# A change to a kernel

A Trainium2 kernel in raw Bass. Each change is traced through the code before it is run; then its result is given, and at the end why.

## The inputs

From the reference program:

~~~python
D_MODEL = 2048
BATCH = 1
SEQ = 128
DEPTH = 2
DEC_BATCH = 1
DEC_SEQ = 128
PAST_LEN = 128
GRID_W = 64
HEAD_DIM = 128
H_A = 6
H_B = 6
KV_B = 2
REP_B = H_B // KV_B
G_C = 4
C_GROUP = 128
W_A = H_A * HEAD_DIM
W_B = H_B * HEAD_DIM
W_C = G_C * C_GROUP
MIX_WIDTH = W_A + W_B + W_C
NA_ROWS = 8
NA_COLS = 16
WIN = 128
BLK = 128
CHUNK = 128
D_FF = -(-8 * D_MODEL // (3 * 256)) * 256
N_MOD = 6
ROPE_BASE = 10000.0
NORM_EPS = 1e-6
ATTN_SCALE = HEAD_DIM ** -0.5
Q_A = 0
K_A = Q_A + W_A
V_A = K_A + W_A
Q_B = V_A + W_A
K_B = Q_B + W_B
V_B = K_B + KV_B * HEAD_DIM
U_C = V_B + KV_B * HEAD_DIM
V_C = U_C + W_C
IN_WIDTH = V_C + W_C
kernel_name = 'hybrid_prefix_diffusion_step'
_drawn_inputs = setup_inputs
def setup_inputs(seed: int = 0) -> dict:
    key = jax.random.key(seed)
    ks = jax.random.split(key, 26)
    def nrm(k, shape, s):
        return jax.random.normal(k, shape, jnp.float32) * s
    D = D_MODEL
    return {
        'x_prompt': nrm(ks[0], (BATCH, SEQ, D), 1.0),
        'x_sample': nrm(ks[1], (DEC_BATCH, DEC_SEQ, D), 1.0),
        'cache_a_k': nrm(ks[2], (DEC_BATCH, DEPTH, H_A, PAST_LEN, HEAD_DIM), 1.0),
        'cache_a_v': nrm(ks[3], (DEC_BATCH, DEPTH, H_A, PAST_LEN, HEAD_DIM), 1.0),
        'cache_b_k': nrm(ks[4], (DEC_BATCH, DEPTH, KV_B, PAST_LEN, HEAD_DIM), 1.0),
        'cache_b_v': nrm(ks[5], (DEC_BATCH, DEPTH, KV_B, PAST_LEN, HEAD_DIM), 1.0),
        'c': nrm(ks[6], (DEC_BATCH, D), 1.0),
        'c_ctx': nrm(ks[7], (D,), 1.0),
        'mod_w': nrm(ks[8], (DEPTH, D, N_MOD * D), 0.5 * D ** -0.5),
        'mod_b': nrm(ks[9], (DEPTH, N_MOD * D), 0.02),
        'norm_mix_pre': 1.0 + nrm(ks[10], (DEPTH, D), 0.05),
        'norm_mix_post': 1.0 + nrm(ks[11], (DEPTH, D), 0.05),
        'norm_ffn_pre': 1.0 + nrm(ks[12], (DEPTH, D), 0.05),
        'norm_ffn_post': 1.0 + nrm(ks[13], (DEPTH, D), 0.05),
        'w_in': nrm(ks[14], (DEPTH, D, IN_WIDTH), D ** -0.5),
        'w_out': nrm(ks[15], (DEPTH, MIX_WIDTH, D), MIX_WIDTH ** -0.5),
        'rpb_a': nrm(ks[16], (DEPTH, H_A, 2 * NA_ROWS - 1, 2 * NA_COLS - 1), 0.3),
        'sink_b': nrm(ks[17], (DEPTH, KV_B, REP_B), 1.0),
        'gmlp_ln_g': 1.0 + nrm(ks[18], (DEPTH, W_C), 0.05),
        'gmlp_ln_b': nrm(ks[19], (DEPTH, W_C), 0.02),
        'gmlp_w': nrm(ks[20], (DEPTH, G_C, CHUNK, CHUNK), CHUNK ** -0.5),
        'gmlp_b': 1.0 + nrm(ks[21], (DEPTH, G_C, CHUNK), 0.1),
        'w_gate': nrm(ks[22], (DEPTH, D, D_FF), D ** -0.5),
        'w_up': nrm(ks[23], (DEPTH, D, D_FF), D ** -0.5),
        'w_down': nrm(ks[24], (DEPTH, D_FF, D), D_FF ** -0.5),
    }
def setup_inputs(seed=0):
    import zlib
    import numpy as np
    out = dict(_drawn_inputs(seed))
    spreads = {}
    factors = {'norm_mix_post': 2.707,
     'norm_ffn_post': 2.92,
     'rpb_a': 5.05,
     'sink_b': 8.0,
     'gmlp_ln_g': 4.256,
     'gmlp_ln_b': 8.0,
     'cache_b_k': 2.89}
    for name, (base, spread) in spreads.items():
        noise = np.random.default_rng([zlib.crc32(name.encode()), seed]).standard_normal(out[name].shape)
        drawn = base * np.exp(spread * noise) if base else spread * noise
        out[name] = __import__('jax').numpy.asarray(drawn.astype(out[name].dtype))
    for name, factor in factors.items():
        out[name] = (out[name] * factor).astype(out[name].dtype)
    return out
~~~

## The kernel

This version passes the check below. Parts that the changes do not touch are left out, as marked.

~~~python
from contextlib import ExitStack
import numpy as np
import concourse.bass as bass
from concourse import mybir
F32 = mybir.dt.float32
F32R = mybir.dt.float32r
ALU = mybir.AluOpType
ACT = mybir.ActivationFunctionType
AX_X = mybir.AxisListType.X
P = 128
D = 2048
KD = D // P
DEPTH = 2
CH = 512
ND = D // CH
# ... lines 16 to 24 left out
NMODC = 6 * D // CH
# ... lines 26 to 29 left out
KB = 2
UNIT = KD // KB
RING = 4
# ... lines 33 to 37 left out
MOD_INIT = 2 * ND
# ... lines 39 to 46 left out
        return [(s, b) for b in range(ND) for s in range(2)]
    return [(s, b) for s in range(2) for b in range(ND)]
TURN_AT = {((0,), 2): (2,), ((0,), 6): (3,), ((0,), 12): (4,), ((0,), 14): (5,), ((1,), 2): (6,), ((1,), 6): (7,)}
def scaled_by_act(l, which, i):
    return i % 2 == 1 if l == which == 0 else i != 2
# ... lines 52 to 64 stand in the diff
def last_use(g):
    return g - RING if g - RING not in EXTRA else g - 2 * RING
MOD_PE = [2, 3, 4, 10]
MOD_DVE = [5, 6, 7, 8, 9, 11]
MPIECES = 2 * KD
FFN_PIECE = [104, 472]
DVE_SPAN = 252
def dve_piece_at(v, i):
# ... lines 73 to 76 left out
    return FFN_PIECE[0] + 7 + DVE_SPAN * (MPIECES * MOD_DVE.index(v) + i) // (4 * MPIECES - 1)
# ... lines 78 to 80 left out
MOD_FETCH = {g - 3: e for g, e in DVE_PIECES.items()}
# ... lines 82 to 85 left out
def dve_op(v, i, s=0):
    return (MOD_DVE.index(v) * MPIECES + i) * 2 + s
APART_BURSTS = (2, 4)
ATT_BURST = [1, 0]
def apart_halves(v):
    l = v // 6
    return [2 * first_chunk(v) + ATT_BURST[l] + i for i in APART_BURSTS] if v in (3, 10) else []
def apart(m, j):
    h = 2 * m + j // 4
    for v in MOD_PE:
        if h in apart_halves(v):
            return v // 6, apart_halves(v).index(h)
    return None
def first_chunk(v):
    return MOD_INIT + ND * MOD_PE.index(v)
def ring_piece(m=None, j=0, v=None, i=0):
    if v is None and m < HALVED:
        return UNIT * (j // 4) + 4 * m + j % 4
    if v is None:
        h = 2 * m + j // 4
        return (m * UNIT + j + MPIECES * sum(d < vector_of(m) for d in MOD_DVE)
                - 4 * sum(a < h for w in MOD_PE for a in apart_halves(w)) - SHARED_PIECES * (vector_of(m) > SHARED))
# ... lines 108 to 114 stand in the diff
OWN = [*range(0, 12), *range(16, 20), *range(28, 32)]
START_END = 16 + 4 * 21
def idle_turn(q):
# ... lines 118 to 126 stand in the diff
    s += [("turn_ck", 0), ("turn_ck", 1), ("score", 0), ("top", 0), ("exp", 0), ("bias",), ("sinks",), ("turn", 1, 2)]
    s += [("turn_ws",), ("score", 1), ("burst", 1), ("top", 1), ("turn", 1, 4), ("turn", 1, 1), ("turn", 1, 3), ("exp", 1), ("soft", 0)]
    s += [("turn", 1, 0), ("turn_p", 0), ("burst", 2), ("soft", 1), ("mix", 0), ("norm_v", 0), ("keep", 0), ("turn_p", 1)]
    s += [("score", 2), ("top", 2), ("burst", 3), ("mix", 1), ("keep", 1), ("exp", 2), ("score", 3), ("top", 3), ("soft", 2)]
    s += [("gate_c", 0), ("exp", 3), ("gate",), ("burst", 4), ("lift", 0), ("turn_p", 2), ("mix", 2), ("norm_v", 1), ("soft", 3)]
    s += [("burst", 5), ("turn_p", 3), ("turn_c", 0), ("keep", 2), ("keep_c", 0), ("gate_c", 1), ("mix", 3), ("lift", 1)]
    s += [("turn_c", 1), ("burst", 6), ("keep", 3), ("keep_c", 1)]
# ... lines 134 to 137 left out
BANKS_OF = {"top": "score", "exp": "score", "keep": "mix", "lift": "gate_c", "keep_c": "turn_c"}
def mod_ends(m):
    return m < MOD_INIT or m % ND == ND - 1
def mod_tail_of(m):
    return m + HALVED if m < MOD_INIT else vector_tail(vector_of(m))
def vector_tail(v):
    return MOD_INIT + v - 2 + HALVED
# ... lines 145 to 157 left out
START_BURSTS = [QUARTER * n + r for n, rs in enumerate(((7, 9, 11, 13), (1, 4, 7, 10, 13, 16), (1, 4, 7, 10, 13, 16), (1, 4, 7, 9, 13)))
                for r in rs]
START_MOD = {g: (2 + i // 2, range(4 * (i % 2), 4 * (i % 2) + 4)) for i, g in enumerate(START_BURSTS)}
START_FETCH = {3: (0, range(4, 8)), 4: (1, range(4, 6)), 5: (1, range(6, 8))}
for i, g in enumerate(START_BURSTS):
    first = (6, 8, 10, 12)[i] if i < 4 else START_BURSTS[i - 2] + 6
    START_FETCH.update({first + h: (START_MOD[g][0], START_MOD[g][1][2 * h:2 * h + 2]) for h in range(2)})
START_ENDS = {g: mod_tail_of(m) for g, (m, js) in START_MOD.items() if js[0] and (m < MOD_INIT or m == MOD_INIT + ND - 1)}
START_MOD.update({g: (m, range(4, 8)) for g, m in START_HALVES.items()})
START_ENDS.update({g: HALVED + m for g, m in START_HALVES.items()})
# ... lines 168 to 176 left out
class Plan:
    def __init__(self):
        self.unit, self.mod, self.use = 0, 0, dict.fromkeys(BANKS, 0)
        self.fills, self.fill = dict.fromkeys(BANKS, 0), {}
        self.at = {}
# ... lines 182 to 186 left out
        self.mods(MOD_INIT)
        for l in range(DEPTH):
# ... lines 189 to 191 left out
            self.mods(0 if l else MOD_WIN)
# ... lines 193 to 195 left out
            self.attention(l)
# ... lines 197 to 199 left out
            self.mods(MOD_OUT[l])
            self.pre(l, 1)
            for g, (_, n) in enumerate(GROUPS):
# ... lines 203 to 211 left out
        self.at[key] = (self.unit, self.mod, dict(self.use))
    def mods(self, n):
# ... lines 214 to 220 left out
    def take(self, bank):
        self.use[bank] += 1
        self.fills[bank] += 1
        self.fill[(bank, self.use[bank] - 1)] = self.fills[bank]
# ... lines 225 to 236 left out
    def attention(self, l):
        uses, got = [], {}
        self.turn_bank = 0
        for step in attention_steps():
            banks = []
            if step[0] in ("turn", "turn_ck", "turn_ws", "turn_c"):
                banks = [self.turn()]
            elif step[0] == "turn_p":
                banks = [self.turn() for _ in range(2 if step[1] < 2 else 3)]
            elif step[0] == "score":
                banks = [self.acc() for _ in score_banks(step[1])]
            elif step[0] == "mix":
                banks = [self.acc() for _ in range(2)]
            elif step[0] == "gate_c":
                banks = [self.acc()]
            elif step[0] == "gate":
                self.gate(l, 0)
            elif step[0] in BANKS_OF:
# ... lines 255 to 257 left out
        self.mods(ND)
        self.at[(l, "attention")] = uses
def build_program(nc, a):
    plan = Plan()
# ... lines 262 to 266 left out
    with ExitStack() as ctx:
        def sem(name):
            return ctx.enter_context(nc.semaphore(name))
        def sb(name, shape, dt=F32, at=ctx):
            return at.enter_context(nc.sbuf_tensor(name, shape, dt))
        bank = {b: ctx.enter_context(nc.psum_tensor(f"bank_{b}", [P, CH], F32)) for b in BANKS}
        sb("to_1024", [P, 224])
        raw = sb("raw", [P, RING, KB, CH])
        mraw = sb("mraw", [P, RING, KB, CH])
        whi = sb("whi", [P, RING, KB, CH], F32R)
        wlo = sb("wlo", [P, RING, KB, CH], F32R)
        x = sb("x", [P, 2, D])
        with ExitStack() as until_keep:
            spare = sb("spare", [P, KD, 2 * P], F32, until_keep)
        xt_hi = sb("xt_hi", [P, KD, 2 * P], F32R)
        with ExitStack() as until_mix:
            gate_ffn = sb("gate_ffn", [P, 2, D], F32, until_mix)
        xt_lo = sb("xt_lo", [P, KD, 2 * P], F32R)
        ffn = ExitStack()
        with ExitStack() as until_ffn:
            gate_mix = sb("gate_mix", [P, 2, D], F32, until_ffn)
        ht_hi = sb("ht_hi", [P, KD, 2 * P], F32R, ffn)
        with ExitStack() as until_acc:
            w_acc = sb("w_acc", [P, 4, KB, CH], F32R, until_acc)
        acc = sb("acc", [P, 2, 2, 2 * CH], F32, ffn)
        with ExitStack() as until_ht:
            shared_raw = sb("shared_raw", [P, 4, KB, CH], F32, until_ht)
        ht_lo = sb("ht_lo", [P, KD, 2 * P], F32R, ffn)
        f = sb("f", [P, 2, D], F32, ffn)
        with ExitStack() as until_hid:
            w_hid = sb("w_hid", [P, 2, KB, CH], F32R, until_hid)
# ... lines 298 to 315 left out
        silu_c = sb("silu_c", [P, 2, KD])
        cond = sb("cond", [P, KD * 2 + 32])
# ... lines 318 to 320 left out
        shift = sb("shift", [P, KD, 2])
        scal = sb("scal", [P, KD, 2])
        gatev = sb("gatev", [P, 2, KD])
        gate_t = sb("gate_t", [2 * KD, P])
# ... lines 325 to 349 left out
        rpb_rows = nc.dram_tensor("rpb_rows", [GRID, DEPTH * NH * 3, PADW], F32, kind="Internal").ap()
        gate_rows = nc.dram_tensor("gate_rows", [DEPTH * 2, 2 * KD, P], F32, kind="Internal").ap()
        filled = {b: sem(f"filled_{b}") for b in BANKS}
        freed = {b: sem(f"freed_{b}") for b in BANKS}
        raw_landed = [sem(f"raw_landed_{i}") for i in range(RING)]
        mraw_landed = [sem(f"mraw_landed_{i}") for i in range(RING)]
        first_landed = [sem(f"first_landed_{i}") for i in range(len(OWN))]
        part_scaled = [sem(f"part_scaled_{s}") for s in range(2)]
        idle_landed = [sem(f"idle_landed_{i}") for i in range(4)]
        apart_landed = [sem(f"apart_landed_{i}") for i in range(4)]
        mod_used = sem("mod_used")
# ... lines 361 to 366 stand in the diff
        lo_ready = sem("lo_ready")
        w_used = sem("w_used")
        half_done = sem("half_done")
        c_loaded = sem("c_loaded")
        const_loaded = sem("const_loaded")
# ... lines 372 to 408 left out
        def weights(g):
            if g not in EXTRA:
                return whi[:, g % RING], wlo[:, g % RING]
# ... lines 412 to 419 left out
        def place_free(engine, g):
            if g in EXTRA:
                if EXTRA[g] in ((1, 2), (1, 3)):
                    engine.wait_ge(acc_read, MOD_DVE.index(8) + 1)
            elif g >= RING:
                engine.wait_ge(w_used, last_use(g) + 1)
        def vec(v, l):
            c = (v * DEPTH + l) * KD
            return vcols[:, c:c + KD].unsqueeze(2).broadcast_to([P, KD, 2])
        def mod_b(l, v):
            c = P * (1 + l) + v * KD
            return vcols[:, c:c + KD].unsqueeze(2).broadcast_to([P, KD, 2])
        def mod_t(l, v):
            c = (l * 6 + v) * KD * 2
            return modt[:, c:c + KD * 2].rearrange("p (t c) -> p t c", c=2)
# ... lines 435 to 442 left out
        def mod_place(q):
            if idle_turn(q) is not None:
                return qkt[:, 8 * (q % 4):8 * (q % 4) + 8, :].rearrange("p (t h) c -> p t (h c)", t=KB) if q % 4 < 2 else (hid, sil)[q % 4 - 2][:]
            if q not in OWN:
                return mraw[:, q % RING]
            if q == 30:
                return f[:, :, 0:CH]
            if q >= 16:
                q -= 12 if q == 31 else 0
                hi = spare[:].rearrange("p k t -> p (k t)")
                lo = gate_ffn[:].rearrange("p s d -> p (s d)")
                t = (hi, lo)[q % 2][:, (12 if q in (28, 29) else 4 + 4 * (q // 2 % 2)) * 2 * P:][:, 0:KB * CH]
            elif q >= 10:
                t = (hid, sil)[q - 10][:].rearrange("p s n -> p (s n)")
            elif q >= 8:
                t = qkt[:, 8 * (q - 8):8 * (q - 7), :].rearrange("p h c -> p (h c)")
            else:
                t = z[:, q // 4, q % 4 * KB * CH + 4 * P:][:, 0:KB * CH]
            return t.rearrange("p (t n) -> p t n", n=CH // 2 if q < 16 else CH)
        def apart_place(n, j):
            hi = spare[:].rearrange("p k t -> p (k t)")
            lo = gate_ffn[:].rearrange("p s d -> p (s d)")
            early = (hi, 6 * 2 * P), (lo, 6 * 2 * P)
# ... lines 466 to 471 stand in the diff
            if q in OWN:
# ... lines 473 to 483 stand in the diff
        def z_read(engine, l, last=0):
            for b in ("A0", "A1", "B0", "B1"):
                engine.wait_ge(freed[b], plan.at[(l, "att")][2][b] + 1 - last)
        def z_complete(engine, l):
            z_read(engine, l)
        def z_but_two(engine, l):
            z_read(engine, l, 1)
# ... lines 491 to 502 left out
        def _(sp):
            def mod_room(q):
                if q < 20 or 28 <= q < 31:
                    return
                q = ring_before(q)
                for v in MOD_DVE:
                    i = q - ring_piece(v=v)
                    if 0 <= i < MPIECES:
                        return sp.wait_ge(acc_step, dve_op(v, i, 1) + 1)
                sp.wait_ge(mod_used, PE_AT[q] + 1)
            def mod_piece(q, lv, k, n):
                src = a["mod_w"][lv, k * P:(k + 1) * P, n:n + KB * CH].rearrange("p (t n) -> p t n", n=CH)
                mod_room(q)
                sp.dma_start(mod_place(q), src).then_inc(mod_landed(q), 16)
            def apart_piece(m, j, k, col):
                l, n = apart(m, j)
                if n == 0:
                    sp.wait_ge(w_used, (plan.at[(l, "win")][0] + W_INC) * UNIT if l else QUARTER * ND)
                else:
                    sp.wait_ge(mod_used, 4 * (apart_halves(vector_of(m))[0] + 1))
                    for step, banks in plan.at[(l, "attention")]:
                        if step[0] == "turn" and step[1] == 1:
                            sp.wait_ge(filled[banks[0][0]], plan.fill[banks[0]])
# ... lines 526 to 539 stand in the diff
                if not (isinstance(u, int) and u * UNIT + ph < RING):
                    sp.wait_ge(lo_ready, u * UNIT + (ph - RING + 1))
                sp.dma_start(raw[:, ph % RING], src.rearrange("(t p) n -> p t n", p=P)).then_inc(
                    raw_landed[ph % RING], 16)
                if u * UNIT + ph in MOD_FETCH:
                    v, i = MOD_FETCH[u * UNIT + ph]
                    mod_piece(ring_piece(v=v, i=i), v // 6, i % KD, v % 6 * D + i // KD * KB * CH)
            def chunk(u, w, row0, col, pieces=UNIT, ph=0):
                for j in range(pieces):
                    piece(u, ph + j, w[row0 + j * KB * P:row0 + (j + 1) * KB * P, bass.ds(col, CH)])
            def mod_chunk(m, l, js=range(UNIT), col=None):
                for j in js:
                    q = ring_piece(m, j)
                    if m < MOD_INIT:
                        k, n, w = (j * KB * P, col * CH, CH) if m >= HALVED else (j % 4 * 4 * P, col * CH + j // 4 * (CH // 2), CH // 2)
                        src = a["mod_w"][l, k:k + KB * CH // w * P, n:n + w]
                        mod_room(q)
                        to = mod_place(q) if q in OWN or m >= HALVED else mraw[:, q % RING].rearrange("p t (h n) -> p (t h) n", n=w)
                        sp.dma_start(to, src.rearrange("(t p) n -> p t n", p=P)).then_inc(mod_landed(q), 16)
                    else:
                        lv, v = divmod(vector_of(m), 6)
                        if apart(m, j):
                            apart_piece(m, j, ND * (m % ND) + j // 2, v * D + j % 2 * KB * CH)
                            continue
                        mod_piece(q, lv, ND * (m % ND) + j // 2, v * D + j % 2 * KB * CH)
            def both(u, w, col, m=0, l=0, behind={}, js=range(UNIT)):
                for j in js:
                    piece(u, j, w[j * KB * P:(j + 1) * KB * P, bass.ds(col, CH)])
                    if j in behind:
                        mod_chunk(m, l, behind[j])
            def first_unit(u, w, col):
                both(u, w, col, js=range(LEAD))
            def both_rest(u, w, col, m, l):
                for j in range(LEAD):
                    mod_chunk(m, l, LOAD_FIRST.get(j, []))
                both(u, w, col, m, l, LOAD_FIRST, range(LEAD, UNIT))
            def start_load(q):
                _, c, j = start_piece(q)
                piece(0, q, a["w_in"][0, j * KB * P:(j + 1) * KB * P, c * CH:(c + 1) * CH])
            for s in range(2):
                sp.dma_start(x[:, s, :], xin[s]).then_inc(x_loaded, 16)
            mod_chunk(0, 0, range(0, 4), start_chunk(0))
            start_load(0)
            mod_chunk(1, 0, range(0, 4), start_chunk(1))
            for q in range(1, ND * QUARTER):
                start_load(q)
                if q in START_FETCH:
                    m, js = START_FETCH[q]
                    mod_chunk(m, 0, js, start_chunk(m))
            for l in range(DEPTH):
                if l:
                    u, _, _ = plan.at[(l, "win")]
                    w = a["w_in"][l]
                    both(u, w, 0, js=range(LEAD, UNIT))
# ... lines 594 to 597 left out
                for i in range(7):
                    if i == 1 - l:
                        first_unit(u, w, 0)
                    mi, js = att_burst(l, i)
                    mod_chunk(m - ND + mi, l, js)
                    if i == 3:
                        both(u, w, 0, js=range(LEAD, UNIT - LATER))
                mi, js = OUT_MODS[l][min(OUT_MODS[l])]
# ... lines 606 to 623 stand in the diff
                    both(u, a["w_gate"][l], c0 * CH, js=range(0 if g else LEAD, UNIT))
                    for i in range(0, n - 1):
                        chunk(i * 2 + (u + 1), a["w_up"][l], 0, i * CH + c0 * CH)
                        chunk(i * 2 + (u + 2), a["w_gate"][l], 0, i * CH + (c0 + 1) * CH)
                    chunk(u + 2 * n - 1, a["w_up"][l], 0, (c0 + n - 1) * CH)
# ... lines 629 to 637 left out
            sp.wait_ge(kv_stored, 16 * 4 * DEPTH)
            for s in range(2):
                for n in range(ND):
                    c = slice(n * CH, (n + 1) * CH)
                    sp.wait_ge(x_new, 16 * DEPTH - 8 + ND * s + n + 1)
                    sp.dma_start(xout[s][:, c], x[:, s, c]).then_inc(x_stored, 16)
            sp.wait_ge(x_stored, 16 * 2 * ND)
        @block.gpsimd
        def _(pool):
# ... lines 647 to 651 left out
            def load(dst, src, s):
                pool.dma_start(dst, src).then_inc(s, 16)
# ... lines 654 to 658 left out
            for v, name in enumerate(["norm_mix_pre", "norm_mix_post", "norm_ffn_pre", "norm_ffn_post"]):
# ... lines 660 to 664 left out
            def power(src, dst, s_in, n_in, s_out):
                pool.wait_ge(s_in, n_in)
                pool.tensor_tensor(dst, src, minus_half[:, 0:dst.shape[-1]], ALU.pow).then_inc(s_out, 1)
# ... lines 668 to 673 left out
            def gate_load(l, which):
                rows = gate_rows[2 * l + which].rearrange("(s k) c -> s (k c)", s=2)
                for s in range(2):
                    load(gate_at[which][:, s, :], rows[s:s + 1, :].broadcast_to([P, D]), gate_loaded)
            def edge_powers(l, which):
                k = 1 + 4 * edge_of(l, which)
                if last_edge(l, which):
                    for s in range(2):
                        power(ms[:, s:s + 1], rstd[:, s:s + 1], ms_ready, k + s + 1, rstd_ready)
                    return
# ... lines 684 to 689 stand in the diff
            pool.wait_ge(pad_cleared, 16)
            load(rpb_pad[:, GRID - 16:GRID + 15].rearrange("(g r) c -> g r c", r=3),
                 a["rpb_a"].rearrange("l h r c -> (l h) r c")[:, 6:9, :], pad_filled)
            pool.wait_ge(pad_filled, 16)
# ... lines 694 to 698 left out
            for l in range(DEPTH):
# ... lines 700 to 710 left out
                for qr in range(2):
                    for kr in range(2):
                        first = (l * NH * 3 + kr - qr + 1) * PADW + GRID - 1
                        src = bass.AP(rpb_rows.tensor, first,
                                      [[DEPTH * NH * 3 * PADW - 1, GRID], [3 * PADW, NH], [1, GRID]])
                        load(bias[qr * GRID:(qr + 1) * GRID, :, kr * GRID:(kr + 1) * GRID], src, att_loaded)
                z_but_two(pool, l)
                if l:
                    pool.wait_ge(acc_read, MOD_DVE.index(9) + 1)
# ... lines 720 to 740 left out
                for step, banks in plan.at[(l, "attention")]:
                    if step in (("mix", 0), ("mix", 1)):
                        for b, i in banks:
                            pool.wait_ge(filled[b], plan.fill[(b, i)])
# ... lines 745 to 750 stand in the diff
                    copy_rows(l + 1)
                pool.wait_ge(w_used, plan.at[(l, "down", 2)][0] * UNIT)
                gate_load(l, 1)
                edge_powers(l, 1)
        @block.tensor
        def _(pe):
# ... lines 757 to 760 left out
            def dense(u, pair, i, hi, lo, nk=KD, ph=0, ready=None, m=None, behind={}, first=0, last=0):
                free(pair + "0", i)
                free(pair + "1", i)
                n = nk // KB
                for js in (range(first), range(first, n - last), range(n - last, n)):
                    together = js.start == first and js.stop == n - last
                    for streams in [(0, 1)] if together else [(0,), (1,)]:
                        for j in js:
                            if streams[0] == 0:
                                pe.wait_ge(lo_ready, u * UNIT + (ph + j + 1))
                            for kb in range(KB):
                                k = j * KB + kb
# ... lines 773 to 776 left out
                                if last and j == n - 1:
                                    mm.then_inc(half_done, 1)
                                continue
                            mm.then_inc(w_used, 1)
                            if j in behind:
# ... lines 782 to 788 stand in the diff
                                       acc[:, c // 2, s, c % 2 * CH:(c % 2 + 1) * CH], start=False, stop=(s == 1))
                mm.then_inc(mod_used, SHARED_PIECES)
            def dve_vector(g):
                if g in MOD_REDUCE:
                    v = MOD_REDUCE[g]
# ... lines 794 to 801 left out
            def products(pair, k, hi, lo, g, kb, nk=KD, first=0, last=None, streams=(0, 1)):
                w_hi, w_lo = weights(g)
                for s in streams:
                    t = slice(s * P, (s + 1) * P)
                    for n, (xs, w) in enumerate([(lo, w_hi), (hi, w_lo), (hi, w_hi)]):
# ... lines 807 to 810 left out
            def start():
# ... lines 812 to 821 left out
                for q in range(ND * QUARTER):
# ... lines 823 to 830 left out
                    for kb in range(KB):
                        mm = products(pair, j * KB + kb, xt_hi, xt_lo, q, kb, first=PARTS[p][0], last=PARTS[p][-1])
# ... lines 833 to 844 left out
            def mod(m, js=range(UNIT)):
                if m >= MOD_INIT:
                    return mod_quarter(m, js)
                for j in js:
                    mraw_ready(pe, ring_piece(m, j))
# ... lines 850 to 852 left out
                    w = mod_place(ring_piece(m, j))
                    for kb in range(KB):
                        k = j * KB + kb
                        g = 32 * (k % 4)
                        mm = pe.matmul(bank["M"][g:g + 32, :], cond[:, 2 * k:2 * k + 32], w[:, kb, :],
                                       start=(k < 4), stop=(k >= KD - 4))
                    mm.then_inc(mod_used, 1)
            def halved_piece(m, j):
                q = ring_piece(m, j)
                w = mod_place(q) if q in OWN else mraw[:, q % RING].rearrange("p t (h n) -> p (t h) n", n=CH // 2)
                for t in range(4):
                    k = 4 * (j % 4) + t
                    mm = pe.matmul(bank["M"][32 * t:32 * t + 32, 0:CH // 2], cond[:, 2 * k:2 * k + 32], w[:, t, :],
                                   start=(k < 4), stop=(k >= KD - 4))
                mm.then_inc(mod_used, 1)
            def mod_quarter(m, js):
                for j in js[::2]:
                    at = apart(m, j)
                    for i in (j, j + 1):
                        if at:
                            pe.wait_ge(apart_landed[i % 4], 16 * (2 * at[0] + at[1] + 1))
                        else:
                            mraw_ready(pe, ring_piece(m, i))
                    k = ND * (m % ND) + j // 2
                    for c in range(ND):
                        w = apart_place(at[1], j + c // 2) if at else mod_place(ring_piece(m, j + c // 2))
                        mm = pe.matmul(bank["M"][32 * c:32 * c + 32, :], cond[:, 2 * k:2 * k + 32], w[:, c % 2, :], start=(k == 0), stop=(k == KD - 1 and vector_of(m) != SHARED))
                        if c % 2:
                            mm.then_inc(mod_used, 1)
            def mod_tail(m):
                if not mod_ends(m):
                    return
                if m == MOD_INIT + ND - 1:
                    pe.wait_ge(ones_ready, 1)
                vector_turn(mod_tail_of(m))
            def vector_turn(i):
# ... lines 889 to 892 left out
                mm.then_inc(filled["T"], 1)
            def turn(b, i, tiles):
                free(b, i)
                for n, t in enumerate(tiles):
                    mm = pe.transpose(bank[b][:, n * P:(n + 1) * P], t, ident[:])
                mm.then_inc(filled[b], 1)
# ... lines 899 to 902 left out
            def pre(l, which):
                done = xt_count(l, which) - 9
                def ready(k, streams):
# ... lines 906 to 910 left out
                    elif k % 4 == 0:
# ... lines 912 to 922 left out
            def gates(l, which):
# ... lines 924 to 926 left out
                pe.matmul(bank[bk][0:2 * KD, 0:P], gatev[:].rearrange("p s k -> p (s k)"), ident[:],
                          start=True, stop=True).then_inc(filled[bk], 1)
            def attention(l):
                got = {}
                z_but_two(pe, l)
                for step, banks in plan.at[(l, "attention")]:
                    kind = step[0]
                    if kind == "burst":
                        mi, js = att_burst(l, step[1])
                        mod(plan.at[(l, "att")][1] + mi, js)
                    elif kind == "gate":
                        gates(l, 0)
                    elif kind == "turn":
# ... lines 940 to 945 left out
                    elif kind == "turn_ck":
# ... lines 947 to 949 left out
                    elif kind == "turn_ws":
                        pe.wait_ge(att_loaded, 16 * N_ATT * (l + 1))
                        turn(*banks[0], [ws[:, g, :] for g in range(GC)])
                    elif kind == "score":
# ... lines 954 to 957 left out
                        for (b, i), heads in zip(banks, score_banks(n)):
                            free(b, i)
                            for j, h in enumerate(heads):
# ... lines 961 to 966 left out
                            mm.then_inc(filled[b], 1)
                    elif kind == "turn_p":
# ... lines 969 to 971 left out
                        for j, (b, i) in enumerate(banks):
                            turn(b, i, blocks[4 * j:4 * j + 4])
                    elif kind == "mix":
# ... lines 975 to 978 left out
                        for (b, i), heads in zip(banks, (range(0, 4), range(4, 6))):
                            free(b, i)
                            for j, h in enumerate(heads):
# ... lines 982 to 984 left out
                                for w, v in enumerate(vs):
                                    mm = pe.matmul(bank[b][:, j * P:(j + 1) * P], v, pt[:, h * (1 + s) + w, :],
                                                   start=(w == 0), stop=(w == s))
                            mm.then_inc(filled[b], 1)
                    elif kind == "gate_c":
# ... lines 990 to 997 left out
                        mm.then_inc(filled[b], 1)
                    elif kind == "turn_c":
# ... lines 1000 to 1007 left out
            pe.transpose(bank["X0"][:, 3 * P:4 * P], vrows[:, 3, :], ident[:]).then_inc(filled["X0"], 1)
# ... lines 1009 to 1012 left out
            mm.then_inc(filled["X1"], 1)
            pe.wait_ge(cond_ready, 1)
            start()
            for l in range(DEPTH):
# ... lines 1017 to 1025 left out
                got = attention(l)
                u, m, use = plan.at[(l, "out")]
                mixed = {0: [("mix", 0), ("mix", 2)], NH: [("mix", 1), ("mix", 3)], 2 * NH: [("turn_c", 0), ("turn_c", 1)]}
                for i in range(ND):
                    at = {q % UNIT: mj for q, mj in OUT_MODS[l].items() if q // UNIT == i}
                    ends = {q % UNIT + 2: mi for q, mi in OUT_ENDS[l].items() if q // UNIT == i}
                    def burst(k, streams):
                        if k % KB == 0 and k // KB - 1 in at:
                            mi, js = at[k // KB - 1]
                            mod(m + mi, js)
                        if l == 0 and k % KB == 0 and i * UNIT + k // KB - 1 == SHARED_REDUCE:
                            shared_reduce()
                        if k % KB == 0 and k // KB in ends:
                            mod_tail(m + ends[k // KB])
# ... lines 1040 to 1046 left out
                for g, (c0, n) in enumerate(GROUPS):
# ... lines 1048 to 1058 left out
                    def hidden_first(k, streams):
                        if k == LAST_TURN * KB:
                            turn_hidden(n - 1)
                        if k == GATE_TURN * KB and g == 1:
# ... lines 1063 to 1080 left out
        def _(act):
            n_sq = [0]
            n_hi = [0]
            def split(u, ph):
                if past_end(u, ph):
                    return
                act.wait_ge(raw_landed[ph % RING], u * (16 * UNIT // RING) + 16 * (ph // RING + 1))
                place_free(act, u * UNIT + ph)
                act.copy(weights(u * UNIT + ph)[0], raw[:, ph % RING]).then_inc(hi_ready, 1)
                if u * UNIT + ph in MOD_ROW:
                    v = MOD_ROW[u * UNIT + ph]
                    act.wait_ge(acc_read, MOD_DVE.index(v) + 1)
                    row(vector_tail(v))
            def fill_of(b, i):
                act.wait_ge(filled[b], plan.fill.get((b, i), i + 1) if isinstance(i, int) else i + 1)
            def square(src, dst):
# ... lines 1097 to 1099 left out
                act.activation(junk[:], src, ACT.Square, accum_out=dst).then_inc(sq_ready, 1)
            def high(dst, src):
                n_hi[0] += 1
                act.copy(dst, src).then_inc(hi_x, 1)
            def mod_row(i):
                if not mod_ends(i):
                    return
                act.wait_ge(mod_used, i * UNIT + UNIT)
                row(mod_tail_of(i))
            def row(i):
                if i:
                    act.wait_ge(filled["T"], i)
                c = slice(0, CH // 2 if i < 2 * HALVED else CH)
                act.copy(mrow[:, c], bank["M"][:, c]).then_inc(mrow_ready, 1)
            def start_row(i):
                act.wait_ge(mod_used, 4 * (i + 1) if i < 2 * HALVED else
                            (i - HALVED) * UNIT + UNIT if i - HALVED < MOD_INIT else (MOD_INIT + ND) * UNIT)
# ... lines 1117 to 1132 left out
            def pre_scale(l, which, i):
# ... lines 1134 to 1139 left out
                if b > 1:
                    act.wait_ge(xt_ready, xt_count(l, which) - 8 + order.index((s, b - 2)) + 1)
# ... lines 1142 to 1231 left out
            def attention(l):
                first_use(ACT.Gelu_apprx_tanh, 2 * l)
                for step, banks in plan.at[(l, "attention")]:
# ... lines 1235 to 1240 left out
                    elif kind in ("turn", "turn_ck", "turn_ws"):
# ... lines 1242 to 1247 left out
                    elif kind == "exp":
# ... lines 1249 to 1254 left out
                        for (b, i), heads in zip(banks, score_banks(n)):
                            for j, h in enumerate(heads):
                                dst = prob[:, n % 2, h, 0:w]
                                src = dst if n == 2 else bank[b][:, j * w:(j + 1) * w]
                                ins = act.activation(dst, src, ACT.Exp, bias=nmax[:, n, h:h + 1],
# ... lines 1260 to 1265 left out
                    elif kind == "turn_p":
                        for j, (b, i) in enumerate(banks):
# ... lines 1268 to 1271 left out
                    elif kind == "keep":
# ... lines 1273 to 1278 left out
                    elif kind == "keep_c":
# ... lines 1280 to 1288 left out
            act.activation(silu_c[:].rearrange("p c t -> p (c t)"), vcols[:, 3 * P:3 * P + 2 * KD],
# ... lines 1290 to 1295 left out
            for l in range(DEPTH):
# ... lines 1297 to 1301 left out
                attention(l)
# ... lines 1303 to 1314 left out
                for g, (c0, n) in enumerate(GROUPS):
# ... lines 1316 to 1322 left out
                    def hidden_high(i):
                        for s in range(2):
                            act.wait_ge(filled[f"X{s}"], i + (use[f"X{s}"] + 1))
# ... lines 1326 to 1337 left out
                    for i in range(ND):
# ... lines 1339 to 1352 left out
                        for s in range(2):
# ... lines 1354 to 1356 left out
                            elif g == 2:
# ... lines 1358 to 1360 left out
        def _(dve):
# ... lines 1362 to 1367 left out
            def split(u, ph):
# ... lines 1369 to 1374 left out
                dve.tensor_tensor(lo, raw[:, ph % RING], hi.bitcast(F32), ALU.subtract).then_inc(lo_ready, 1)
# ... lines 1376 to 1379 left out
            def accumulate(v, i):
                h, k = divmod(i, KD)
                q = ring_piece(v=v, i=i)
                mraw_ready(dve, q)
                w = mraw[:, q % RING].rearrange("p t n -> p (t n)")
                if i == 0 and MOD_DVE.index(v):
                    dve.wait_ge(acc_read, MOD_DVE.index(v))
# ... lines 1387 to 1390 left out
                        ins = dve.tensor_scalar(to, w, c, None, ALU.mult)
                    else:
                        dve.wait_ge(acc_step, dve_op(v, i, s) - 1)
                        ins = dve.scalar_tensor_tensor(out=to, in0=w, scalar=c, in1=to, op0=ALU.mult, op1=ALU.add)
                    ins.then_inc(acc_step, 1)
# ... lines 1396 to 1403 stand in the diff
                    to = acc[:, h, s, :]
                    if n < 2:
                        ins = dve.tensor_scalar(to, w, c, None, ALU.mult)
                    else:
                        dve.wait_ge(shared_step, 2 * n + s - 3)
                        ins = dve.scalar_tensor_tensor(out=to, in0=w, scalar=c, in1=to, op0=ALU.mult, op1=ALU.add)
                    ins.then_inc(shared_step, 1)
            def fill_of(b, i):
                dve.wait_ge(filled[b], plan.fill.get((b, i), i + 1) if isinstance(i, int) else i + 1)
            def mod_cols(i):
                if not mod_ends(i):
                    return
                vector_cols(vector_of(i))
            def start_cols(i):
                if i == vector_tail(2):
                    return vector_cols(2)
                dve.wait_ge(filled["T"], i + 1)
# ... lines 1421 to 1423 left out
                src = bank["T"][:, 0:n * P].rearrange("p (t g q) -> p t q g", t=n, g=4)[:, :, 0:2, :]
                dve.tensor_reduce(dst, src, AX_X, ALU.add).then_inc(freed["T"], 1)
            def vector_cols(v):
                dve.wait_ge(filled["T"], vector_tail(v) + 1)
                dst = modt[:, v * KD * 2:(v + 1) * KD * 2].rearrange("p (c t s) -> p c t s", c=ND, s=2)
                src = bank["T"][:].rearrange("p (t c q) -> p c t q", t=4, c=ND)[:, :, :, 0:2]
                dve.tensor_copy(dst, src).then_inc(freed["T"], 1)
            def mean_square(sums, n_sq, c=slice(0, 2)):
                dve.wait_ge(sq_ready, n_sq)
                link(dve.tensor_reduce(msum[:, c], sums[:, c], AX_X, ALU.add))
                dve.tensor_scalar(ms[:, c], msum[:, c], 1.0 / D, EPS, ALU.mult, ALU.add).then_inc(ms_ready, 1)
            def low(dst, src, hi, s_out):
                n_hi[0] += 1
                dve.wait_ge(hi_x, n_hi[0])
                dve.tensor_tensor(dst, src, hi.bitcast(F32), ALU.subtract).then_inc(s_out, 1)
            def norm_vectors(l, which, ks=slice(0, KD), m=None):
# ... lines 1440 to 1450 left out
            def pre_scale(l, which, i):
# ... lines 1452 to 1457 left out
                if b > 1:
                    dve.wait_ge(xt_ready, xt_count(l, which) - 8 + order.index((s, b - 2)) + 1)
# ... lines 1460 to 1468 left out
            def turnover(l, which, u, ph, pieces, split):
                now, end = edge_of(l, which), last_edge(l, which)
                sq, rs = sq_count(l, which), 1 + 4 * now
                c = slice((ND - 1) * CH, D)
# ... lines 1473 to 1586 left out
            def gates(l, which):
# ... lines 1588 to 1591 left out
                dve.tensor_copy(gate_t[:], bank[bk][0:2 * KD, 0:P]).then_inc(freed[bk], 1)
# ... lines 1593 to 1607 left out
            def attention(l):
                for step, banks in plan.at[(l, "attention")]:
# ... lines 1610 to 1612 left out
                    elif kind == "bias":
# ... lines 1614 to 1618 left out
                    elif kind == "gate":
                        gates(l, 0)
                    elif kind in ("turn", "turn_ck", "turn_ws"):
# ... lines 1622 to 1627 left out
                    elif kind == "top":
# ... lines 1629 to 1654 left out
                    elif kind == "soft":
# ... lines 1656 to 1665 left out
                    elif kind == "turn_p":
                        for j, (b, i) in enumerate(banks):
# ... lines 1668 to 1671 left out
                    elif kind == "keep":
# ... lines 1673 to 1678 left out
                    elif kind == "norm_v":
# ... lines 1680 to 1711 left out
            for b in BANKS:
                dve.memset(clear[:, BANKS.index(b):BANKS.index(b) + 1], 0.0).then_inc(freed[b], 1)
# ... lines 1714 to 1724 left out
            for l in range(DEPTH):
# ... lines 1726 to 1755 left out
                for g, (c0, n) in enumerate(GROUPS):
                    u, _, use = plan.at[(l, "up", g)]
                    def multiply(u, i):
                        dve.wait_ge(w_used, u * UNIT + UNIT)
                        dve.wait_ge(filled["X1"], i + use["X1"])
# ... lines 1761 to 1848 left out
~~~

## The check

Each version is built for the chip and then run in the instruction-level simulator with its race detector on. The run must end, and the outputs must be finite and agree with the reference within bounds. A version can fail by a data race, a semaphore race, a deadlock, NaN or inf, wrong values, a read of memory that it has not written, or a refusal by the build. The simulator fills memory that was never written with NaN and refuses most reads of bytes that still belong to an earlier tile. The race detector takes semaphore waits and drains, with what follows from them, as order. Queue order serves between TensorE's matmuls and transposes, except in the row-tile case below; on another engine it does not order a compute instruction's write after an earlier compute instruction's read, whatever the distance. It also counts as data races, when nothing orders them, two engines on one PSUM bank and 32-partition quadrant, reads included; two matmuls from different row tiles of one tiling mode into one bank and quadrant; and two Pool instructions in which different Q7 cores both read or both write the same 16 partitions, the cores being counted from each operand's start partition. A wait on an engine's compute instruction covers its earlier compute instructions. Most reads of SBUF or PSUM bytes last written under another tensor's name are refused, padding included.

## Change 1, to the kernel above

~~~diff
--- before.py
+++ after.py
@@ -52,13 +52,14 @@
 def edge_of(l, which):
     return 2 * l + which
 SHARED = 4
-SHARED_PIECES = KD
-SHARED_AT = [1 + 3 * n // 2 for n in range(SHARED_PIECES)]
+SHARED_K = 10
+SHARED_PIECES = 2 * (KD - SHARED_K)
+SHARED_AT = [2 + 9 * n // 5 for n in range(SHARED_PIECES)]
 SHARED_REDUCE = 25
-OUT_MODS = [{q: (h // 2, range(4 * (h % 2), 4 * (h % 2) + 4)) for h, q in enumerate((4, 10, 16, 22))},
+def shared_steps(n):
+    return 2 * (n + 1)
+OUT_MODS = [{q: (h // 2, range(4 * (h % 2), 4 * (h % 2) + 4)) for h, q in enumerate((3, 8, 13, 18, 23))},
             {2: (-1, range(4, 8))}]
-OUT_FETCH = [{q + 3 + h: (mi, js[2 * h:2 * h + 2]) for q, (mi, js) in mods.items() if q > 4 for h in range(2)}
-             for mods in OUT_MODS]
 OUT_ENDS = [{0: -1, SHARED_REDUCE: ND - 1}, {2: -1}]
 EDGE_PIECE = [104, 368, 472]
 EXTRA = {g + e: (edge, e) for edge, g in enumerate(EDGE_PIECE) for e in range(RING)}
@@ -108,7 +109,7 @@
     return MOD_INIT * UNIT + MPIECES * (v - 2) + i - 4 * sum(len(apart_halves(w)) for w in MOD_PE if w < v) - SHARED_PIECES
 def pe_pieces():
     return [(m, j) for m in range(MOD_INIT + ND * len(MOD_PE)) for j in range(UNIT)
-            if not apart(m, j) and m - first_chunk(SHARED) not in (2, 3)]
+            if not apart(m, j) and (vector_of(m) != SHARED or m < MOD_INIT or ND * (m - first_chunk(SHARED)) + j // 2 < SHARED_K)]
 def vector_of(m):
     return 0 if m < MOD_INIT else MOD_PE[(m - MOD_INIT) // ND]
 PE_AT = {ring_piece(m, j): ring_piece(m, j) if m < HALVED else m * UNIT + j for m, j in pe_pieces()}
@@ -118,9 +119,12 @@
     i = (q - 16) // 4
     return i // 2 - (i > 3) if q < START_END and q not in OWN and i > 0 and i % 2 else None
 def ring_turn(q):
-    return (q - 12) // 8 if q < START_END else 11 + (q - START_END) // RING
+    return (q - 12) // 8 if q < START_END else 11 + (q - START_END) // RING - sum(p < q and p % RING == q % RING for p in POOL_ASKS)
+def pool_turn(q):
+    return sum(p < q and p % RING == q % RING for p in POOL_ASKS)
 def ring_before(q):
     return q - 12 if q < 32 else q - 16 if 36 <= q < 40 else q - 8 if q < START_END else q - RING
+POOL_ASKS = [ring_piece(first_chunk(SHARED) + OUT_MODS[0][b][0], j) for b in sorted(OUT_MODS[0])[1:] for j in OUT_MODS[0][b][1]]
 BANKS = ["A0", "A1", "B0", "B1", "M", "X0", "X1", "T"]
 def attention_steps():
     s = [("turn", 0, 1), ("turn", 0, 3), ("burst", 0), ("gelu", 0), ("gelu", 1), ("turn", 0, 0), ("turn", 0, 2), ("turn", 0, 4)]
@@ -361,6 +365,8 @@
         acc_step = sem("acc_step")
         acc_read = sem("acc_read")
         shared_landed = [sem(f"shared_landed_{i}") for i in range(4)]
+        shared_later = [sem(f"shared_later_{i}") for i in range(4)]
+        pool_landed = [sem(f"pool_landed_{i}") for i in range(RING)]
         shared_step = sem("shared_step")
         ones_ready = sem("ones_ready")
         hi_ready = sem("hi_ready")
@@ -466,6 +472,11 @@
             late = (z[:, 1, :], Q_A), (z[:, 1, :], Q_B)
             t, c = (((hi, 12 * 2 * P), (lo, 12 * 2 * P)) + (late if n else early))[j % 4]
             return t[:, c:c + KB * CH].rearrange("p (t n) -> p t n", t=KB)
+        def shared_ready(engine, n):
+            if n < 4:
+                engine.wait_ge(shared_landed[n], 16)
+            else:
+                engine.wait_ge(shared_later[n % 4], 16 * (n // 4))
         def shared_place(n):
             return shared_raw[:, n % 4]
         def mraw_ready(engine, q):
@@ -473,11 +484,15 @@
                 engine.wait_ge(first_landed[OWN.index(q)], 16)
             elif idle_turn(q) is not None:
                 engine.wait_ge(idle_landed[q % 4], 16 * (idle_turn(q) + 1))
+            elif q in POOL_ASKS:
+                engine.wait_ge(pool_landed[q % RING], 16 * (pool_turn(q) + 1))
             else:
                 engine.wait_ge(mraw_landed[q % RING], 16 * (ring_turn(q) + 1))
         def mod_landed(q):
             if q in OWN:
                 return first_landed[OWN.index(q)]
+            if q in POOL_ASKS:
+                return pool_landed[q % RING]
             return (mraw_landed if idle_turn(q) is None else idle_landed)[q % 4]
         def xt_count(l, which):
             return 10 + 9 * (2 * l + which)
@@ -526,14 +541,11 @@
                 src = a["mod_w"][l, k * P:(k + 1) * P, col:col + KB * CH].rearrange("p (t n) -> p t n", n=CH)
                 sp.dma_start(apart_place(n, j), src).then_inc(apart_landed[j % 4], 16)
             def shared_piece(n):
-                if n < 4:
-                    for step, banks in plan.at[(0, "attention")]:
-                        if step in (("mix", 3), ("turn_c", 1)):
-                            for b, i in banks:
-                                sp.wait_ge(filled[b], plan.fill[(b, i)])
-                else:
-                    sp.wait_ge(shared_step, 2 * (n - 3))
-                k, c = KD // 2 + n // 2, SHARED * D + n % 2 * KB * CH
+                for step, banks in plan.at[(0, "attention")]:
+                    if step in (("mix", 3), ("turn_c", 1)):
+                        for b, i in banks:
+                            sp.wait_ge(filled[b], plan.fill[(b, i)])
+                k, c = SHARED_K + n // 2, SHARED * D + n % 2 * KB * CH
                 src = a["mod_w"][0, k * P:(k + 1) * P, c:c + KB * CH].rearrange("p (t n) -> p t n", n=CH)
                 sp.dma_start(shared_place(n), src).then_inc(shared_landed[n % 4], 16)
             def piece(u, ph, src):
@@ -606,18 +618,13 @@
                 mod_chunk(m + mi, l, js)
                 both(u, w, 0, js=range(UNIT - LATER, UNIT))
                 if l == 0:
-                    for n in range(4):
+                    for n in range(2):
                         shared_piece(n)
                 for q in range(UNIT, ND * UNIT):
                     i, j = divmod(q, UNIT)
                     both(u + i, w, i * CH, js=[j])
-                    if q in OUT_FETCH[l]:
-                        mi, js = OUT_FETCH[l][q]
-                        mod_chunk(m + mi, l, js)
-                    if l == 0:
-                        for n in range(4, SHARED_PIECES):
-                            if SHARED_AT[n - 4] + 8 == q:
-                                shared_piece(n)
+                    if l == 0 and q in (UNIT, UNIT + 1):
+                        shared_piece(2 + q - UNIT)
                 first_unit(plan.at[(l, "up", 0)][0], a["w_gate"][l], 0)
                 for g, (c0, n) in enumerate(GROUPS):
                     u, _, _ = plan.at[(l, "up", g)]
@@ -684,6 +691,26 @@
                 for s in (0, 0, 1, 1):
                     k += 1
                     power(ms[:, s:s + 1], rstd[:, s:s + 1], ms_ready, k, rstd_ready)
+            def shared_request(n):
+                pool.wait_ge(shared_step, shared_steps(n - 4))
+                k, c = SHARED_K + n // 2, SHARED * D + n % 2 * KB * CH
+                src = a["mod_w"][0, k * P:(k + 1) * P, c:c + KB * CH].rearrange("p (t n) -> p t n", n=CH)
+                pool.dma_start(shared_place(n), src).then_inc(shared_later[n % 4], 16)
+            def burst_request(m, js):
+                for j in js:
+                    q = ring_piece(m, j)
+                    pool.wait_ge(mod_used, PE_AT[ring_before(q)] + 1)
+                    k, c = ND * (m - first_chunk(SHARED)) + j // 2, SHARED * D + j % 2 * KB * CH
+                    src = a["mod_w"][0, k * P:(k + 1) * P, c:c + KB * CH].rearrange("p (t n) -> p t n", n=CH)
+                    pool.dma_start(mod_place(q), src).then_inc(mod_landed(q), 16)
+            def out_requests():
+                bursts = sorted(OUT_MODS[0])
+                for t in range(ND * UNIT):
+                    if t in bursts[:-1]:
+                        mi, js = OUT_MODS[0][bursts[bursts.index(t) + 1]]
+                        burst_request(plan.at[(0, "out")][1] + mi, js)
+                    if t in SHARED_AT[:-4]:
+                        shared_request(SHARED_AT.index(t) + 4)
             power(ms[:], rstd[:], ms_ready, 1, rstd_ready)
             pool.wait_ge(xt_ready, 2)
             load(rpb_pad, a["c_zero"], pad_cleared)
@@ -745,6 +772,8 @@
                     elif step == ("turn_c", 0):
                         pool.wait_ge(filled[banks[0][0]], plan.fill[banks[0]])
                 gate_load(l, 0)
+                if l == 0:
+                    out_requests()
                 edge_powers(l, 0)
                 gate_store(l, 1)
                 if l + 1 < DEPTH:
@@ -782,7 +811,7 @@
                                 mod(m, behind[j])
                             dve_vector(u * UNIT + ph + j)
             def shared_reduce():
-                pe.wait_ge(shared_step, 2 * SHARED_PIECES)
+                pe.wait_ge(shared_step, shared_steps(SHARED_PIECES - 1))
                 for s in range(2):
                     for c in range(ND):
                         mm = pe.matmul(bank["M"][32 * c:32 * c + 32, :], ones_row[:, s, :],
@@ -1396,8 +1425,8 @@
             def shared_accumulate(n):
                 if n == 0:
                     dve.wait_ge(kv_stored, 16 * 4)
-                k, h = KD // 2 + n // 2, n % 2
-                dve.wait_ge(shared_landed[n % 4], 16 * (n // 4 + 1))
+                k, h = SHARED_K + n // 2, n % 2
+                shared_ready(dve, n)
                 w = shared_place(n).rearrange("p t n -> p (t n)")
                 for s in range(2):
                     c = cond[:, 2 * k + s:2 * k + s + 1]
~~~

### Trace

1. Hunks in order.
- Constants: `SHARED_K = 10`, `SHARED_PIECES` 16 to 12, a new `SHARED_AT`, five entries in `OUT_MODS[0]`, `OUT_FETCH` gone.
- `pe_pieces`, `ring_turn`, `pool_turn`, `POOL_ASKS`: numbering of the `mraw` ring.
- Semaphores `shared_later` (4) and `pool_landed` (4), with `shared_ready`, `mraw_ready` and `mod_landed`.
- SP: `shared_piece` keeps pieces 0 to 3. The fetches for the later out bursts leave SP.
- Pool: `shared_request`, `burst_request`, `out_requests`, placed between `gate_load(l, 0)` and `edge_powers(l, 0)`.
- PE: the wait of `shared_reduce`. DVE: `k` and the landing wait of `shared_accumulate`.

2. Does the split of vector 4 cover every k once? `first_chunk(4)` is 8 + 4*2 = 16. PE pieces satisfy `ND * (m - 16) + j // 2 < 10`: all of chunks 16 and 17, and j 0 to 3 of chunk 18. That is 20 pieces, k 0 to 9. DVE takes n 0 to 11 with `k = SHARED_K + n // 2`, so k 10 to 15. The sources in `burst_request` use the same k and column as `mod_chunk` did. The coverage by definition is complete.

3. Ring numbers. The two apart halves of vector 3 are 27 and 29, so 8 pieces are taken off. m=16 gives q 120..127, m=17 gives 128..135, m=18 with j 0..3 gives 136..139. Vector 5 starts at 64 + 96 - 8 - 12 = 140. No gap. `POOL_ASKS` is 124..139. SP still fetches 120..123, through the `min(OUT_MODS[l])` call. `ring_turn(120)` is 11 + 5 = 16, and `ring_turn(140)` is 11 + 10 - 4 = 17, the next landing of that slot on `mraw_landed`. Counts agree.

4. Can a Pool DMA overwrite an `mraw` slot still being read? For q=124, `ring_before` is 120 and `PE_AT[120]` is 128, so Pool waits for `mod_used` 129. The matmul at c=1 that last reads piece j posts that count. For q=139 it waits on 135, count 144. Each `pool_landed[r]` has one DMA in flight: the next is asked only after PE consumed the former, and PE waited for its full 16. The Trainium skill page on DMA asks for exactly the full count per slot. SP's q=140 waits for `PE_AT[136] + 1` = 145. These accesses are ordered.

5. Shared slots. Request n=4 waits `shared_steps(0)` = 2, both reads of slot 0. n=11 waits 16, both reads of piece 7. `shared_later[n % 4]` is waited at 16 for n 4..7 and 32 for n 8..11. Pieces 0..3 use `shared_landed` once each at 16. The reducer waits `shared_steps(11)` = 24, and 12 pieces times two streams give 24. That closes.

6. Could the fetches arrive too late and lock? `SHARED_AT` is 2, 3, 5, 7, 9, 11, 12, 14, 16, 18, 20, 21. SP asks piece 2 after out piece 8, whose raw slot needs the split of out piece 4, and DVE needs shared piece 2 at 5. Piece 3 follows out piece 9, which needs split 5, and is used at 7. Pool's trips: at t=2 request 4; at t=3 ring pieces 124..127, then request 5; at t=14 request 11; at t=18 ring pieces 136..139. Each waits only on work at or before its t, and its use is later. Pool's own order closes no cycle.

7. Does PE run all five bursts? The keys come from `enumerate((3, 8, 13, 18, 23))`. For output column chunk i PE builds `at = {q % UNIT: mj ... if q // UNIT == i}` and tests `k % KB == 0 and k // KB - 1 in at`.
- q=3: i=0, key 3, met at k // KB = 4, k=8.
- q=8: i=1, key 0, met at k=2.
- q=13: i=1, key 5, met at k=12.
- q=18: i=2, key 2, met at k=6.
- q=23: i=2, key 7, needs k // KB = 8, k=16.
The contraction has `KD` = 16 k-steps, since `n = nk // KB` is 8 and `k = j * KB + kb` ends at 15, so k // KB - 1 ends at 6. The former keys were 4, 2, 0 and 6, the last of which is just reachable. Key 7 is not. The call to `dense` itself and anything after it within the loop is left out; the printed `burst` has no branch for a burst behind piece 7, nor does the next chunk's `at` take it over, for i=3 selects only q // UNIT == 3.

8. What does the missing burst do? Its four pieces, m=18, j 0..3, would post `mod_used` 145..148. After four bursts the count is 128 + 16 = 144. `shared_reduce` is met at i=3, k // KB = 2 (25 = 24 + 2 - 1), and adds `SHARED_PIECES` = 12, giving 156. The tail of vector 4 is m=19, and the ACT side has `act.wait_ge(mod_used, i * UNIT + UNIT)`, that is 160. The formula for a complete vector is 20 + 12 = 32 above 128, so the constants themselves expect all five bursts.

9. Can anything later supply the four missing counts? The next PE bursts of vector 10 lie in layer 1. Before them PE needs weights, and `split` on ACT must copy each raw piece first. ACT stands at the row wait for 160. PE also needs the row from ACT in `mod_tail`. The increments on which ACT waits are therefore behind ACT's own work. Pool's request for 136..139 does run, and its landing has no reader in that burst.

10. Is a race met before that stop? The DMA for q=140 waits 145. With 156 posted by the reduction it could pass with slot 0 unread, but PE never reads that piece, and `mraw_ready` for 140 is a separate count. No unordered pair shows up on the printed lines. The bank stays with PE until the tail.

11. The ring numbering, slot reuse and semaphore counts of the moved requests hold. The weak place is the key 23: PE's callback is never called with the k that would run it, which leaves `mod_used` at 156 against a wait of 160. The forecast is a hang, with the reservation that the lines around the `dense` call are left out and could serve key 7.

Verdict before the run: it deadlocks (chance of passing: 27 in 100).

### Result

The version deadlocked.

~~~text
DeadlockException: Deadlock detected!
simulate(): machine quiescent with 9 timeline(s) still parked — deadlock:
  Core 0: ACT waits for PE, PE waits for ACT.
  Core 0: ACT is stuck at I-14902 (EventSemaphore, just before kernel.py:1142): mod_used (Sem154) is 156 and must be >= 160. PE I-9801 (Matmult, kernel.py:908) would add 1, but comes 4467 instructions after I-4837, where PE is stuck; 31 more instructions would add to it.
  Core 0: PE is stuck at I-4837 (EventSemaphore, just before kernel.py:921): mrow_ready (Sem189) is 12 and must be >= 13. ACT I-14903 (TensorCopy, kernel.py:1142) would add 1, but comes 1 instruction after I-14902, where ACT is stuck; 7 more instructions would add to it.
  Core 0: PL is stuck at I-2404 (TensorTensor, kernel.py:674): ms_ready (Sem193) is 1 and must be >= 2. DVE I-18291 (TensorScalarPtr, kernel.py:1463) would add 1, but comes 12 instructions after I-18270, where DVE is stuck; 13 more instructions would add to it.
  Core 0: SP is stuck at I-540 (DMACopy, kernel.py:554): lo_ready (Sem172) is 102 and must be >= 103. DVE I-18271 (TensorTensor, kernel.py:1404) would add 1, but comes 1 instruction after I-18270, where DVE is stuck; 633 more instructions would add to it.
  Core 0: DVE is stuck at I-18270 (EventSemaphore, just before kernel.py:1404): hi_ready (Sem171) is 102 and must be >= 103. ACT I-1490
~~~

## Trying a fix

Steps 7 to 9 found it: `OUT_MODS` key 23 is never served. PE's `mod_used` stays at 156 against ACT's 160, and PE is parked on ACT's `mrow_ready` 13. Key 22 is the last reachable place in chunk 2, still ahead of `SHARED_REDUCE`.

~~~diff
--- before.py
+++ after.py
@@ -59,5 +59,5 @@
 def shared_steps(n):
     return 2 * (n + 1)
-OUT_MODS = [{q: (h // 2, range(4 * (h % 2), 4 * (h % 2) + 4)) for h, q in enumerate((3, 8, 13, 18, 23))},
+OUT_MODS = [{q: (h // 2, range(4 * (h % 2), 4 * (h % 2) + 4)) for h, q in enumerate((3, 8, 13, 18, 22))},
             {2: (-1, range(4, 8))}]
 OUT_ENDS = [{0: -1, SHARED_REDUCE: ND - 1}, {2: -1}]
~~~

Key 22 gives chunk 2 the key 6, met at k = 14. The burst brings `mod_used` to 148 and the reduction to 160, as ACT asks. Pool still asks for ring pieces 136 to 139 at t = 18, behind burst 18 and ahead of 22. The four other bursts ran once each by the count of 156. The remaining risk is a later fault in the new ring turns or in left-out lines, which the early stop hid. Chance of passing: 79 in 100.

The patched version passed the check.

The run confirms that with key 22 the program ends and its values agree; the patched version was not run on a chip. The patch cures the fault: the burst for k 8 and 9 now runs. It adds no wait and keeps all of the change except one burst's place, a piece earlier than the change set it. No other printed key of `OUT_MODS` or `OUT_ENDS` lies out of reach.

## Why change 1 failed

The rule is in the code's own test: `burst` serves a key only where `k // KB - 1` equals `q % UNIT`, and k ends at 15, so the last key served in a chunk is 6. Before the change the keys were 4, 10, 16 and 22, all within reach. A chip would hang too: the wait is unsatisfiable, which the Trainium skill's page on debugging hangs names as a usual cause (not run).

The trace in hindsight. The forecast was right. Step 7 decided it by finding the key out of reach, and step 8 derived both counts that the message then reported. Step 7 rested partly on the left-out lines around the out `dense` call; the result settles that doubt, for nothing there served key 7. Step 9's claim that later increments sit behind the stop is borne out by "4467 instructions after I-4837". Step 10 missed a pair, for it looked only at the reader: SP's DMA for q=140 and Pool's for q=136 write the same slot, and with the burst missing nothing waits for the `pool_landed` of 136, so a count of 156 would let SP's write go without any order after Pool's. The run reported the deadlock and no such race; with key 22 PE waits for that landing before it posts 145. The patched version keeps the Pool requests, ring turns and shared semaphores of steps 3 to 6 and passes, which supports those steps in the simulator.

To carry over. When a change moves work to new keys of a schedule table, check each key against the exact test in the loop that consumes it, at the last trip above all, and sum the increments against the later wait.
